# A change to a kernel

A Trainium2 kernel in raw Bass. Each change is traced through the code before it is run; then its result is given, and at the end why.

## The inputs

From the reference program:

~~~python
D_MODEL = 1024
BATCH = 1
SEQ = 512
DEPTH = 1
EPS = 1e-6
NEG_INF = -1e30
FORCE_SCORE = 1e4
N_BRANCH = 3
GMLP_WIDTH = 1024
GMLP_GROUPS = 4
GMLP_GROUP_DIM = GMLP_WIDTH // GMLP_GROUPS
GMLP_CHUNK = 128
NSA_HEADS = 16
NSA_KV_GROUPS = 4
NSA_HEAD_DIM = 64
NSA_HPG = NSA_HEADS // NSA_KV_GROUPS
NSA_Q_WIDTH = NSA_HEADS * NSA_HEAD_DIM
NSA_KV_WIDTH = NSA_KV_GROUPS * NSA_HEAD_DIM
CMP_BLOCK = 32
CMP_STRIDE = 16
CMP_HIDDEN = 256
SEL_BLOCK = 64
SEL_TOP_N = 16
WINDOW = 512
NSA_Q_CHUNK = 64
RNN_WIDTH = 1024
RNN_HEADS = 16
RNN_HEAD_DIM = RNN_WIDTH // RNN_HEADS
CONV_WIDTH = 4
LRU_C = 8.0
D_FF = -(-8 * D_MODEL // (3 * 256)) * 256
IN_SPLITS = (GMLP_WIDTH, GMLP_WIDTH, NSA_Q_WIDTH, 6 * NSA_KV_WIDTH, N_BRANCH * NSA_HEADS, RNN_WIDTH, RNN_WIDTH, N_BRANCH * D_MODEL)
D_IN = sum(IN_SPLITS)
DEPTH_2 = 2
ATT_PATTERNS = ((128, 1), (512, 4), (2048, 16))
N_ATT_GROUPS = 3
ATT_HEADS_PER_GROUP = 4
ATT_HEAD_DIM = 128
ATT_OUT = ATT_HEADS_PER_GROUP * ATT_HEAD_DIM
def setup_inputs(seed=0):
    out = dict(first_inputs(seed))
    for name, value in second_inputs(seed + 1).items():
        if name != "x":
            out[name + "_2"] = value
    return out
def setup_inputs(seed=0):
    import zlib
    import numpy as np
    out = dict(_drawn_inputs(seed))
    spreads = {}
    factors = {'gmlp_ln_g': 2.895,
     'gmlp_ln_b': 3.111,
     'nsa_pe_k': 8.0,
     'rnn_ba': 6.623,
     'rnn_bx': 4.555,
     'norm_w_2': 8.0,
     'b_ada_2': 8.0,
     'ret_gn_w_2': 8.0,
     'final_norm_w_2': 5.71}
    for name, (base, spread) in spreads.items():
        noise = np.random.default_rng([zlib.crc32(name.encode()), seed]).standard_normal(out[name].shape)
        drawn = base * np.exp(spread * noise) if base else spread * noise
        out[name] = __import__('jax').numpy.asarray(drawn.astype(out[name].dtype))
    for name, factor in factors.items():
        out[name] = (out[name] * factor).astype(out[name].dtype)
    return out
~~~

## The kernel

This version passes the check below. Parts that the changes do not touch are left out, as marked.

~~~python
import numpy as np
import concourse.bass as bass
from concourse import mybir
from contextlib import ExitStack
S = 512
D = 1024
KT = D // 128
TT = S // 128
D_FF = 2816
FT = D_FF // 128
EPS = 1e-6
NEG = -1e30
# ... lines 13 to 27 left out
R0 = 72
ALL = slice(0, 512)
# ... lines 30 to 34 left out
        self.sem, self.step, self.n, self.at = sem, step, 0, {}
# ... lines 36 to 42 left out
    def by(self, *key):
        return self, self.at.get(key, 0) if Signal.counting else self.at[key]
# ... lines 45 to 47 left out
    def then_inc(self, sem, step):
        return self
# ... lines 50 to 64 left out
def f(ap):
    return ap.bitcast(F32)
# ... lines 67 to 69 left out
    return [[t[:, c] for t in tiles] for c in HALF]
def on(points, c):
# ... lines 72 to 77 stand in the diff
    if g == 0:
        return t.rearrange("p (i a r) -> p i r a", a=32, r=4)[:, x, ys[0]:ys[1], :]
    return t.rearrange("p (i a r) -> p r i a", a=32, r=4)[:, x, ys[0]:ys[1], :]
# ... lines 81 to 93 left out
    def __init__(self, name, sqs, acc, before=None, by="dve"):
        self.name, self.sqs, self.acc, self.before, self.by = name, sqs, acc, before, by
        self.summed, self.freed, self.tail = {0: None, 1: None}, {}, {0: [], 1: []}
        self.direct = KT - 1
class Split:
    def __init__(self, hi, lo, kt):
        self.hi, self.lo, self.kt = hi, lo, kt
        self.h, self.l = [(None, None)] * kt, [(None, None)] * kt
        self.spent, self.spent_k = None, {}
    def spent_at(self, k):
        return self.spent_k.get(k, self.spent)
class Tile:
    def __init__(self, s, k, x, h, l):
        self.s, self.k, self.x, self.h, self.l = s, k, x, h, l
        self.hi, self.lo, self.ends = x.hi[:, k, :], x.lo[:, k, :], k == 7
def program(nc, A, out):
# ... lines 110 to 112 left out
    def signal(name, step=1):
        signals.append(Signal(ctx.enter_context(nc.semaphore(name)), step))
        return signals[-1]
    def lane(name):
        return signal(name, 16)
    def at(name, kb, shape, dt=F32):
        return nc.alloc_sbuf_tensor_at(name, shape, dt, offset=base + int(round(kb * 1024)))
# ... lines 120 to 135 left out
    XR = at("XR", R0 + 112, [128, KT, 512])
# ... lines 137 to 173 left out
    PP = [at(f"PP{i}", R0 + 96 + 8 * i, [128, 2, 2, 512]) for i in range(3)]
# ... lines 175 to 185 left out
    mod = at("mod", 5, [128, 2, 24])
    s1 = at("s1", 5.25, [128, 2, 8])
    g4 = at("g4", 5.3125, [128, 2, 8])
# ... lines 189 to 193 left out
    Fhi = at("Fhi", R0, [128, FT, 512], F32R)
    Flo = at("Flo", R0 + 44, [128, FT, 512], F32R)
# ... lines 196 to 201 stand in the diff
    halfpi = at("halfpi", 5.5625, [128, 1])
    pos = at("pos", R0 + 76, [128, 512], I32)
# ... lines 204 to 216 left out
    PB = [at(f"PB{i}", R0 + 80 + 7.5 * i, [128, 1920]) for i in range(2)]
# ... lines 218 to 271 left out
    w_rounded = signal("w_rounded")
    act_norm, act_soft, act_cmp, act_rnn = signal("act_norm"), signal("act_soft"), signal("act_cmp"), signal("act_rnn")
    act_kqv, act_rg, act_gmlp, act_nsa = signal("act_kqv"), signal("act_rg"), signal("act_gmlp"), signal("act_nsa")
    act_merge, act_mod, act_o, act_ffn = signal("act_merge"), signal("act_mod"), signal("act_o"), signal("act_ffn")
    act_rot, act_att, act_ret, act_proj = signal("act_rot"), signal("act_att"), signal("act_ret"), signal("act_proj")
    ready0, dve_norm, dve_soft, dve_cmp = signal("ready0"), signal("dve_norm"), signal("dve_soft"), signal("dve_cmp")
    dve_rnn, dve_kqv, dve_rg, dve_gmlp = signal("dve_rnn"), signal("dve_kqv"), signal("dve_rg"), signal("dve_gmlp")
# ... lines 279 to 285 stand in the diff
            self.e, self.passed = e, {}
        def wait_ge(self, *points):
# ... lines 288 to 304 left out
        times = cmp_times = out_high = out_add = out_split = merge_gate = merge_b = merge_y = merge_branch = merge_split = nothing
# ... lines 306 to 311 left out
        def stream(self):
            self.src = [(A[x], i) for x in ("wa", "wb") for i in range(A[x].shape[0])]
# ... lines 314 to 320 stand in the diff
                self.free.append(x)
            return more[name]
# ... lines 323 to 326 left out
        def gone(self, slots):
            assert not any(self.slot[s] in slots for s in range(self.t // 8, self.sent))
            return [self.slot_free[x] for x in slots]
        def send(self, most=8):
            while self.sent < len(self.src) and self.free and most:
                most -= 1
# ... lines 333 to 344 stand in the diff
            self.send()
            self.old = self.sent
        def tile(self, calm=False):
            s, k = divmod(self.t, 8)
            if k == 0 and calm:
                self.cut_to(s)
            elif k == 0:
                self.pump()
                self.cut_to(s)
                for gen in list(self.beside):
                    if next(gen, None) is None:
# ... lines 356 to 367 stand in the diff
            if self.stays[x]:
                self.free.append(x)
        def later(self, gen):
            self.back.append([gen, 0])
            return self.back[-1]
# ... lines 373 to 382 left out
        def finish(self, task):
            if task in self.back:
                for _ in task[0]:
                    pass
                self.back.remove(task)
        def run(self, gen):
            for n in gen:
                self.tick(n or 1)
        def product(self, X, key, evac, kt=KT, singly=False):
            b = self.main.take()
            for k in range(kt):
                tile, ends = self.tile(), k == kt - 1
                names = [(*key, 0)] * ends + [("slab", tile.s)] * tile.ends + [(*key, "k", k)] * singly
                self.tile_sums(banks[b][:, :], tile, X, k, ALL, k == 0, ends, self.freed[b], names)
                if tile.ends:
                    self.slab_done(tile.s)
                if singly:
                    X.spent_k[k] = sums.by(*key, "k", k)
                if ends:
                    X.spent = sums.by(*key, 0)
                    self.freed[b] = evac(banks[b][:, :], sums.by(*key, 0), ALL)
                yield 1
        def product_t(self, X, key, width, spots, evac, tokens=lambda x, t: x[:, 128 * t:128 * t + 128]):
# ... lines 406 to 408 left out
            for k in range(KT):
                if k % per == 0:
                    s, slab, ready = self.whole()
                    hi, lo = (x[:, :, :].rearrange("p k n -> p (k n)") for x in (slab.hi, slab.lo))
                cols = slice(width * (k % per), width * (k % per) + width)
                for t, (b, c) in enumerate(spots):
# ... lines 415 to 423 left out
                    if t == most and k == KT - 1:
                        X.spent = sums.by(*key, t)
                    done += width
# ... lines 427 to 437 stand in the diff
                                kept[n, k] = self.tile(calm=True)
                    if before and n0 == 0:
                        before(h)
                    if h and deep > 1 and n0 == 0:
                        self.cut_to(self.cut + 1)
                    bank = [open_[h] if open_ else self.wide.take() for _, _, _, _, open_ in parts[n0:n0 + deep]]
                    for x, k in enumerate(parts[n0][1]):
                        for n in group:
                            X, ks, key, evac, open_ = parts[n]
                            if h == 0 and deep == 1:
                                kept[n, k] = self.tile(calm)
                            b, tile, ends = bank[n - n0], kept[n, k], k == ks[-1]
                            names = [(*key, c.start)] * ends + [("slab", tile.s)] * (h and tile.ends)
                            self.tile_sums(banks[b][:, 0:256], tile, X, k, c, k == ks[0] and not open_, ends, self.freed[b], names)
                            if h and tile.ends:
                                self.slab_done(tile.s)
# ... lines 454 to 462 stand in the diff
                                self.freed[b] = evac(banks[b][:, 0:256], sums.by(*key, c.start), c)
                if after:
                    after(h)
        def norm_add(self, N, k, x, x_ready, c, scale=1., by=None):
            hs, key = (0, 1) if c == ALL else (c.start // 256,), (N.name, k, c.start)
            if k == 0:
                self.square(N.acc[:, c], x, key, scale, None, [x_ready, N.before])
                for h in hs:
                    N.summed[h] = act_norm.by("square", *key)
                return act_norm.by("square", *key)
            i = k % len(N.sqs)
            q = N.sqs[i][:, c]
            self.square(q, x, key, scale, by, [x_ready, [N.freed.get((i, h)) for h in hs], N.before])
            done = (dve_norm if by else act_norm).by("square", *key)
            for h in hs:
                if k >= N.direct:
                    N.tail[h].append((i, done))
            if k < N.direct:
                self.add_square(N, N.acc[:, c], q, key, [done, [N.summed[h] for h in hs]])
                for h in hs:
                    N.summed[h] = N.freed[i, h] = (dve_norm if N.by == "dve" else pool_norm).by("add", *key)
            return done
        def norm_end(self, N, c, gap=1):
            h = c.start // 256
            b = self.wide.take()
            parts = [(N.acc, N.summed[h])] + [(N.sqs[i], done) for i, done in N.tail[h]]
            self.row_sums(N, h, banks[b][:, 0:2], parts, self.freed[b])
            small = rstds[:, 2 * h:2 * h + 2]
            self.root(N, h, banks[b][:, 0:2], small, self.rstds_free[h])
            self.freed[b] = [act_norm.by("root", N.name, h)]
            self.inverse(N, h, small)
            yield gap
            N.b = b = self.wide.take()
            self.held.add(b)
            N.r = banks[b][:, 0:256]
            self.row_spread(N, h, N.r, small, self.freed[b])
            N.m = norm_sums.by("spread", N.name, h)
            self.rstds_free[h] = N.m
# ... lines 501 to 507 stand in the diff
                who = (by or "pool") if odd else "dve"
                self.h_rest(N, k, c, hs[k % len(hs)], shift and shift(k), odd, who)
                done = (dve_norm if who == "dve" else pool_norm).by("rest", N.name, k, h)
                gone[k % len(hs)] = done
                self.H.h[k] = tuple(act_norm.by("h", N.name, k, i) if i <= h else None for i in range(2))
# ... lines 513 to 525 stand in the diff
            self.n_warm += 1
            self.warm(n, self.n_warm)
            self.freed[7] = [norm_sums.by("warm", self.n_warm)]
        def raw_input(self, h):
            for k in range(KT):
                self.gained(h, k)
# ... lines 532 to 540 stand in the diff
            for k in range(KT):
                self.norm_add(self.first, k, XR[:, k, c], x_in[2 * h + k // 4].by(0), c)
        def begin(self, h):
            c, N = HALF[h], self.first
            yield 17 if h else 9
            for n in self.norm_end(N, c, 4):
# ... lines 547 to 890 left out
        def evac_o(self, name, dst, N, g, o_ready, *before):
            def at_(n):
                def evac(o, done, c):
                    point = self.norm_add(N, n, o, done, c, scale=.5)
                    self.o_evac(name, dst, n, o, c, g, [done, before])
                    here = act_o.by(name, n, c.start)
                    for h in ((0, 1) if c == ALL else (c.start // 256,)):
                        o_ready[n, h] = here
                    return [point, here]
                return evac
# ... lines 901 to 923 stand in the diff
            tasks = []
            slots = self.extend(name, *slots_free)
# ... lines 926 to 933 stand in the diff
            def evac(o, done, c):
# ... lines 935 to 974 left out
        def attend(self, L, hh):
# ... lines 976 to 1002 left out
            def times(x, k):
# ... lines 1004 to 1029 left out
        def evac_turn(self, L, r, what, t, places, *points):
            def evac(o, done, c):
# ... lines 1032 to 1038 left out
                def parts():
# ... lines 1040 to 1110 left out
        def walk(self):
# ... lines 1112 to 1125 left out
            H = self.H = Split(each(Hhi), each(Hlo), KT)
# ... lines 1127 to 1180 left out
            for u in range(len(SUBS) + 2):
# ... lines 1182 to 1185 left out
                parts = [(self.filler, 8 if 16 <= u < 18 else (4, 4, 3, 3)[u // 4] if u < 16 else 4)]
# ... lines 1187 to 1198 left out
            Y = Split(each(Yhi), each(Ylo), KT)
# ... lines 1200 to 1224 left out
            o_ready, x_ready = {}, {}
            evac = self.evac_o("O", O, n_post, 0, o_ready, y_split)
            for n in range(3):
# ... lines 1228 to 1236 stand in the diff
                self.first_gated(i)
# ... lines 1238 to 1247 stand in the diff
            self.beside.clear()
            F.h = [(act_ffn.by("f", n),) * 2 for n in range(FT)]
            F.l = [(dve_ffn.by("f", n),) * 2 for n in range(FT)]
            f_done = dve_ffn.by("f", FT - 1)
            o_ready, x_ready = {}, {}
# ... lines 1253 to 1269 left out
            def x_chain(h, H_free, o_ready=o_ready, x_ready=x_ready):
# ... lines 1271 to 1273 left out
            for L in range(2):
                x_ready, x_parts, x_chain, x_free, layer_free = self.layer(L, H, x_ready, x_parts, x_chain, x_free, layer_free)
# ... lines 1276 to 1278 left out
            tasks = []
# ... lines 1280 to 1283 left out
        def raw(self, i, x, o, done, c):
            self.raw_evac(i, x, o, done, c)
            return [act_ffn.by("raw", i, x, c.start)]
        def evac_gate(self, n, norm_done):
            def evac(o, done, c):
                self.ffn_gate(n, o, done, norm_done)
                return [dve_ffn.by("gate", n)]
            return evac
# ... lines 1292 to 1296 left out
        def rotations(self, norm_done):
# ... lines 1298 to 1300 left out
            for i, (period, bits, count) in enumerate(((8192 * np.pi, 6, 9), (2 * np.pi, 10, 5), (2 * np.pi, 10, 5))):
                self.angle_turns(i, period)
                rest = period
                for _ in range(count):
# ... lines 1305 to 1307 left out
                    part = np.round(rest / unit) * unit
                    self.angle_part(float(part))
                    rest -= part
                    yield 6
            self.angle_end()
        def layer(self, L, H, x_ready, x_parts, x_chain, x_slots_free, layer_free):
            self.main.which = [0, 1]
            before = layer_free()
# ... lines 1316 to 1323 stand in the diff
            self.load_dilated(L, begun)
            self.q_free, self.k_free, self.v_free = [begun, begun], [begun, begun], [begun, begun]
# ... lines 1326 to 1329 left out
            for hh in range(4):
                i2 = hh % 2
                v_free = self.v_free[i2]
                if hh:
# ... lines 1334 to 1340 stand in the diff
                self.run(self.product(H, ("bv", L, hh, 0), self.turned_to(L, hh, 0, v_free)))
                self.run(self.product(H, ("za", L, hh), self.silu(("za", L, hh), YAT[:, hh, :], begun)))
                while self.turns:
                    self.finish(self.turns.pop(0))
                if task:
                    self.finish(task)
# ... lines 1347 to 1367 left out
            RS = Split(each(RShi), each(RSlo), KT)
# ... lines 1369 to 1391 left out
            x_ready = {}
# ... lines 1393 to 1395 left out
            def x_chain(h, H_free):
                if L:
                    yield from self.last(h, N, x_ready, RS.spent)
                    return
                c = HALF[h]
# ... lines 1401 to 1407 stand in the diff
    ROWS = slice(0, 64), slice(64, 128)
    WIDTH = (128, 256, 256, 256, 256, 256, 256, 256)
    START = [sum(WIDTH[:n]) for n in range(8)]
# ... lines 1411 to 1413 left out
    def sub(u):
        slot = u % 3
# ... lines 1416 to 1425 left out
    class Sp(Order):
        def load_start(self):
            self.e.dma_start(par[:, :], A["par"]).then_inc(*par_in(0))
        def load_x(self, i):
            c, ks = HALF[i // 2], slice(4 * (i % 2), 4 * (i % 2) + 4)
            self.e.dma_start(XR[:, ks, c], A["x"][:, ks, c]).then_inc(*x_in[i](0))
# ... lines 1432 to 1441 left out
        def load_slab(self, s, x, dram, i, free):
            self.wait_ge(free)
            self.e.dma_start(x.raw[:, :, :], dram[i]).then_inc(*x.come(s))
        def load_gmlp(self):
            self.wait_ge(sums.by("gate", 7, 1))
            self.e.dma_start(wst[:, :, :], A["wst"]).then_inc(*wst_in(0))
            self.e.dma_start(bs[:, :, :].rearrange("p g t -> p (g t)"), A["bs"].broadcast_to([128, 512])).then_inc(*bs_in(0))
# ... lines 1449 to 1476 left out
    class Pe(Order):
# ... lines 1478 to 1572 left out
        def times(self, u, s, k, ob, bank_free):
# ... lines 1574 to 1662 left out
    class Act(Order):
        def put(self, o, a, func=ACT.Copy, **kw):
            return self.e.activation(o, a, func, **kw)
# ... lines 1666 to 1769 left out
        def exps(self, u, n):
            slot, width = u % 3, 128 * (SUBS[u][1] + 1)
            mn, l, r = sub(u)
            dst = PP[slot][:, n // 2, n % 2, 0:width]
            self.wait_ge(dve_nsa.by("least", u, n))
            self.put(dst, dst, ACT.Exp, scale=-1., bias=mn[:, n:n + 1], accum_out=l[:, n:n + 1]).then_inc(*act_nsa("exp", u, n))
        def high_part(self, key, src, hi, points):
            self.wait_ge(*points, dve_gmlp.by("ya", KT - 1), dve_rg.by("yc", KT - 1))
            self.put(hi, src).then_inc(*act_nsa("high", *key))
# ... lines 1779 to 1794 left out
        def merge_y(self, br, n, o, done):
            before = dve_merge.by("part", br, n - 2) if n > 1 else dve_merge.by("part", 0, KT + n - 2) if br else [
                turned_.by("pt", len(SUBS) - 1, 3), self.pt_free, act_nsa.by("y", 15), pool_nsa.by("y", 15)]
            self.wait_ge(done, before)
# ... lines 1799 to 1807 left out
        def o_evac(self, name, dst, n, o, c, g, points):
            self.wait_ge(ready0.by("gh"), *points)
# ... lines 1810 to 1816 stand in the diff
            self.wait_ge(dve_ffn.by("up", i))
            self.put(Fhi[:, i, :], f2[i][:, :]).then_inc(*act_ffn("f", i))
        def ffn_gate(self, n, o, done, norm_done):
            self.wait_ge(done, dve_ffn.by("gate", n - 2), norm_done)
            self.put(th[n % 2][:, :], o, ACT.Tanh, scale=.5).then_inc(*act_ffn("tanh", n))
        def ffn_up(self, n, o, done, norm_done):
            self.wait_ge(dve_ffn.by("up", n), norm_done, [act_rot.by("cos"), act_rot.by("sin")] if n >= 16 else None)
            self.put(Fhi[:, n, :], f2[n % 2][:, :]).then_inc(*act_ffn("f", n))
# ... lines 1825 to 1827 left out
            self.wait_ge(dve_rot.by("size"), act_rot.by("sin"))
            self.put(cos[:, :], ang_n[:, :], ACT.Sin, scale=-1., bias=halfpi[:, :]).then_inc(*act_rot("cos"))
# ... lines 1830 to 1838 stand in the diff
            k = kB[hh % 2][g]
            if g == 0:
# ... lines 1841 to 1845 left out
        def rows_split(self, key, t, hi, lo, b, points):
            self.wait_ge(*points)
            self.put(hi, banks[b][:, :].rearrange("p (t g n) -> p t g n", t=2, g=2)).then_inc(*act_att(*key, t))
# ... lines 1849 to 1858 left out
        def silu2(self, key, dst, o, points):
            self.wait_ge(*points)
            self.put(dst, o, ACT.Tanh, scale=.5).then_inc(*act_att(*key))
# ... lines 1862 to 1906 left out
    class Dve(Order):
        def tt(self, o, a, b, op):
            return self.e.tensor_tensor(o, a, b, op)
        def ts(self, o, a, s1_, s2_, op0, op1=None):
            if s2_ is None:
                return self.e.tensor_scalar(o, a, s1_, None, op0)
# ... lines 1913 to 1922 stand in the diff
            self.wait_ge(par_in.by(0))
            self.ts(gh[:, :], par[:, PAR["g_post_mix"]:PAR["g_post_mix"] + 24], .5, None, ALU.mult).then_inc(*ready0("gh"))
            self.ts(half[:, :], par[:, PAR["ba"]:PAR["ba"] + 16], .5, None, ALU.mult).then_inc(*ready0("half"))
        def gained(self, h, k):
            c = HALF[h]
            self.wait_ge(act_norm.by("raw", k, h))
            self.stt(Glo[k][:, c], XR[:, k, c], P("g_pre_mix", k), f(Ghi[k][:, c]), ALU.mult, ALU.subtract).then_inc(*dve_norm("raw", k, h))
# ... lines 1930 to 1940 left out
        def h_scaled(self, N, k, c, t, scale, points):
            self.wait_ge(*points)
            self.stt(t, XR[:, k, c], scale, N.r, ALU.mult, ALU.mult).then_inc(*dve_norm("scaled", N.name, k, c.start // 256))
        def h_rest(self, N, k, c, t, shift, odd, who):
# ... lines 1945 to 1948 left out
            if shift is not None:
                self.stt(Hlo[:, k, c], t, shift, f(Hhi[:, k, c]), ALU.add, ALU.subtract).then_inc(*dve_norm("rest", N.name, k, h))
            else:
                self.tt(Hlo[:, k, c], t, f(Hhi[:, k, c]), ALU.subtract).then_inc(*dve_norm("rest", N.name, k, h))
# ... lines 1953 to 2002 left out
        def cmp_keys(self, b, bank_free):
            self.wait_ge(cmp_sums.by("key"), dve_cmp.by("zero"))
            for g in range(4):
                dst = kc[64 * (g % 2):64 * (g % 2) + 64, g // 2, :].rearrange("p (s a n) -> p s a n", s=2, a=2)[:, :, g % 2, :]
# ... lines 2007 to 2010 left out
        def cmp_values(self, b, bank_free):
            self.wait_ge(cmp_sums.by("value"), dve_cmp.by("zero"), act_norm.by("h", "first", KT - 1, 1), pool_norm.by("rest", "first", KT - 1, 1))
            for g in range(4):
                a, o = 32 * (g % 2), banks[b][0:32, 64 * g:64 * g + 64]
                dst = vc[a:a + 32, g // 2, g % 2, :]
# ... lines 2016 to 2122 left out
        def least(self, u, n, b):
            slot, width = u % 3, 128 * (SUBS[u][1] + 1)
# ... lines 2125 to 2137 left out
        def low_part(self, key, src, hi, lo):
            self.wait_ge(act_nsa.by("high", *key))
            self.tt(lo, src, f(hi), ALU.subtract).then_inc(*dve_nsa("low", *key))
# ... lines 2141 to 2145 left out
        def ada_begin(self, l, free):
            self.wait_ge(act_mod.by("c", l))
            self.stt(cc[l][:, :], wm[l][2][:, :], 1., cc[l][:, :], ALU.add, ALU.mult).then_inc(*dve_mod("c", l))
        def ada_row(self, l, n):
            x = wm[l][n % 3][:, :]
            self.wait_ge(ada_in[n % 3].by(l, n), dve_mod.by("c", l))
            self.e.tensor_tensor_reduce(x, x, cc[l][:, :], .5, 0., ALU.mult, ALU.add, mod[:, l, n:n + 1]).then_inc(*dve_mod("row", l, n))
        def ada_end(self, l):
            self.wait_ge(dve_mod.by("row", l, 23))
            self.tt(mod[:, l, :], mod[:, l, :], par[:, PAR["b_ada"] + 24 * l:PAR["b_ada"] + 24 * l + 24], ALU.add).then_inc(*dve_mod("mod", l))
            self.wait_ge(dve_mod.now())
            self.stt(s1[:, l, :], mod[:, l, 8:16], 1., par[:, PAR["norm_w"] + 8 * l:PAR["norm_w"] + 8 * l + 8], ALU.add, ALU.mult).then_inc(
                *dve_mod("s1", l))
            self.ts(g4[:, l, :], mod[:, l, 16:24], .25, None, ALU.mult).then_inc(*dve_mod("g4", l))
# ... lines 2160 to 2162 left out
        def merge_split(self, br, k, free):
            src = (U, RG)[br]
            self.wait_ge(act_merge.by("y", br, k))
            self.tt(Ylo[:, k, :], src[:, k, :], f(Yhi[:, k, :]), ALU.subtract).then_inc(*dve_merge("y", br, k))
        def merge_branch(self, br, n, o, done):
            before = [dve_merge.by("m sum", br, n - 1) if n else dve_merge.by("m sum", 0, KT - 1) if br else None, dve_merge.by("b", n)]
            if n == 0 and br == 0:
                before += [turned_.by("pt", len(SUBS) - 1, 3), self.pt_free, act_nsa.by("y", 15), pool_nsa.by("y", 15)]
            self.wait_ge(done, act_merge.by("g", br, n), before)
            self.stt(tmp[:, :], G2[n % 2][:, :], 1., o, ALU.add, ALU.mult).then_inc(*dve_merge("part", br, n))
            self.wait_ge(dve_merge.now())
            self.tt(M[:, n, :], M[:, n, :], tmp[:, :], ALU.add).then_inc(*dve_merge("m sum", br, n))
            if br:
                self.wait_ge(act_merge.by("m", n))
# ... lines 2177 to 2187 stand in the diff
            self.wait_ge(dve_ffn.now(), act_ffn.by("raw", i, 1, 256))
            self.tt(f2[i][:, :], f1[i][:, :], f2[i][:, :], ALU.mult).then_inc(*dve_ffn("up", i))
            self.wait_ge(act_ffn.by("f", i))
            self.tt(Flo[:, i, :], f2[i][:, :], f(Fhi[:, i, :]), ALU.subtract).then_inc(*dve_ffn("f", i))
        def ffn_gate(self, n, o, done, norm_done):
            i = n % 2
            self.wait_ge(act_ffn.by("tanh", n), dve_ffn.by("up", n - 2))
            self.stt(f1[i][:, :], th[i][:, :], 1., o, ALU.add, ALU.mult).then_inc(*dve_ffn("gate", n))
        def ffn_up(self, n, o, done, norm_done):
            i = n % 2
            self.wait_ge(done, dve_ffn.by("gate", n), dve_ffn.by("f", n - 2))
            self.tt(f2[i][:, :], f1[i][:, :], o, ALU.mult).then_inc(*dve_ffn("up", n))
            self.wait_ge(act_ffn.by("f", n))
            self.tt(Flo[:, n, :], f2[i][:, :], f(Fhi[:, n, :]), ALU.subtract).then_inc(*dve_ffn("f", n))
        def angle_begin(self, norm_done):
            self.wait_ge(norm_done)
# ... lines 2204 to 2213 left out
        def angle_part(self, part):
            self.wait_ge(dve_rot.now())
            self.stt(ang[:, :], ang_n[:, :], -part, ang[:, :], ALU.mult, ALU.add).then_inc(*dve_rot("part", dve_rot.n))
# ... lines 2217 to 2219 left out
            self.wait_ge(dve_rot.now())
            self.stt(ang_n[:, :], ang[:, :], -1., ang[:, :], ALU.mult, ALU.max).then_inc(*dve_rot("size"))
# ... lines 2222 to 2231 stand in the diff
            k = kB[hh % 2][g]
            if g == 0:
                ins = self.tt(k[:, 1, c], o, f(k[:, 0, c]), ALU.subtract)
            else:
                hi, lo = (k[:, i, :].rearrange("p (r t) -> p r t", r=4)[:, :, c.start // 4:c.stop // 4] for i in range(2))
                ins = self.tt(lo, o.rearrange("p (t r) -> p r t", r=4), f(hi), ALU.subtract)
            ins.then_inc(*dve_att("k", L, hh, g, c.start))
        def rows_split(self, key, t, hi, lo, b, points):
            self.wait_ge(act_att.by(*key, t))
            self.tt(lo, banks[b][:, :].rearrange("p (t g n) -> p t g n", t=2, g=2), f(hi), ALU.subtract).then_inc(*dve_att(*key, t))
        def v_turn(self, L, hh, g, i, b, bank_free, points):
            hi, lo = value_rows(hh, g)
            self.wait_ge(act_att.by("vt", L, hh, g))
            self.tt(lo, banks[b][:, :].rearrange("p (s n) -> p s n", s=TT), f(hi), ALU.subtract).then_inc(*dve_att("vt", L, hh, g))
        def silu2(self, key, dst, o, points):
            self.wait_ge(act_att.by(*key))
            self.stt(dst, dst, 1., o, ALU.add, ALU.mult).then_inc(*dve_att(*key))
        def att_least(self, L, hh, n, b, first, p_free):
            i2, w = hh % 2, WIDTH[n]
            dst, mk, a = PB[i2][:, START[n]:START[n] + w], mB[:, START[n]:START[n] + w], stat[i2][:, n:n + 1]
            col = 0 if first else 256
            self.wait_ge(att_scored.by(L, hh, n | 1 if n < 4 else n), dilated_in.by(L), p_free)
            if n == 0 or n > 3:
                c1 = 128 if n == 0 else 256
                self.tt(dst, banks[b][:, c1:c1 + w], mk, ALU.add).then_inc(*dve_att("masked", L, hh, n))
                self.wait_ge(dve_att.now())
                mk = dst
            self.e.tensor_tensor_reduce(dst, banks[b][:, col:col + w], mk, -SC, 3e38, ALU.add, ALU.min, a).then_inc(*dve_att("least", L, hh, n))
        def att_join(self, L, hh):
# ... lines 2261 to 2263 left out
            for x in range(2):
                y = st[:, 32 + 32 * x:64 + 32 * x].rearrange("p (k x y) -> p k x y", k=2, x=4)
                self.wait_ge(act_att.by("exp", L, hh, 7))
                self.tt(y, own[:, :, 1 - x, :].unsqueeze(2).broadcast_to([128, 2, 4, 4]), E_, ALU.mult).then_inc(*dve_att("across", L, hh, x))
# ... lines 2268 to 2270 left out
            self.tt(A_, st[:, 0:8], st[:, 16:24], ALU.min).then_inc(*dve_att("both", L, hh))
# ... lines 2272 to 2274 left out
            self.tt(d, A_.unsqueeze(1).broadcast_to([128, 2, 8]), mine[:, :, 0, :], ALU.subtract).then_inc(*dve_att("less", L, hh))
# ... lines 2276 to 2321 left out
        def ret_decay(self, L, r, mb, b, af_free, a_free):
# ... lines 2323 to 2326 left out
            self.tt(aB[mb][1][:, 0:n], a[:, 0:n], f(aB[mb][0][:, 0:n]), ALU.subtract).then_inc(*dve_ret("a", L, r, mb))
# ... lines 2328 to 2333 left out
        def ret_aggr(self, L, r):
# ... lines 2335 to 2343 left out
            for t in range(TT):
                self.ts(oB[:, t, :], oB[:, t, :], ag[:, t, 0:1], rs[:, t:t + 1], ALU.subtract, ALU.mult).then_inc(*dve_ret("normed", L, r, t))
# ... lines 2346 to 2352 left out
        def proj_ret(self, L, n, o, done, W_free):
# ... lines 2354 to 2358 left out
            self.tt(WSlo[n], MB[n][:, :], f(WShi[n]), ALU.subtract).then_inc(*dve_proj("w", L, n))
        def att_split(self, L, k, free):
            self.wait_ge(act_proj.by("ya", L, k))
            self.tt(YSlo[:, k, :], YAT[:, k, :], f(YShi[:, k, :]), ALU.subtract).then_inc(*dve_proj("ya", L, k))
        def ret_split(self, L, k, free):
            self.wait_ge(act_proj.by("yr", L, k))
            self.tt(RSlo[:, k, :], ZR[k][:, :], f(RShi[:, k, :]), ALU.subtract).then_inc(*dve_proj("yr", L, k))
        def x_out(self, L, n, o, c, points):
            self.wait_ge(dve_mod.by("g4", L), *points)
            self.stt(XR[:, n, c], o, g4[:, L, n:n + 1], XR[:, n, c], ALU.mult, ALU.add).then_inc(*dve_proj("x", L, n, c.start))
        def final(self, h, k, c, N, points):
# ... lines 2370 to 2377 stand in the diff
            if N.by == "pool":
                self.wait_ge(*points)
                self.e.tensor_tensor(acc, acc, q, ALU.add).then_inc(*pool_norm("add", *key))
        def h_rest(self, N, k, c, t, shift, odd, who):
            h = c.start // 256
            if who == "pool":
                self.wait_ge(act_norm.by("shifted" if shift is not None else "h", N.name, k, h))
                self.e.tensor_tensor(Hlo[:, k, c], t, f(Hhi[:, k, c]), ALU.subtract).then_inc(*pool_norm("rest", N.name, k, h))
        def cmp_weights(self, gp, i):
# ... lines 2387 to 2389 left out
            self.e.tensor_tensor(c, c, r.unsqueeze(2).broadcast_to([128, 8, 32]), ALU.mult).then_inc(*pool_nsa("cmp", gp, i))
# ... lines 2391 to 2397 left out
        def out_split(self, u, v):
# ... lines 2399 to 2402 left out
            self.e.tensor_tensor(Ylo[y], ov[v % 2][:, :, :], f(Yhi[y]), ALU.subtract).then_inc(*pool_nsa("y", v))
# ... lines 2404 to 2410 left out
        def rotate_second(self, L, r, what, i, j, o, points):
            a, b_ = rot[0:2] if what == "q" else rot[2:4]
            self.wait_ge(dve_ret.by("sine", L, r, what))
            self.e.tensor_tensor(a[:, :], a[:, :], vfB[i][:, :], ALU.subtract).then_inc(*pool_ret("turned", L, r, what, 0))
# ... lines 2415 to 2457 left out
def layout(i):
    w = i["w_in"][0]
    at = np.cumsum([0, 1024, 1024, 1024] + [256] * 6 + [48, 1024, 1024, 3072]).tolist()
# ... lines 2461 to 2470 left out
    part = lambda x, n: tiles(x[:, 128 * n:128 * n + 128])
# ... lines 2472 to 2491 left out
        at = np.cumsum([0, 1536, 1536, 1536, 512] + [1024] * 6).tolist()
# ... lines 2493 to 2525 left out
    gap = np.arange(512)[None, :] - np.arange(128)[:, None]
# ... lines 2527 to 2566 left out
~~~

## The check

Each version is built for the chip and then run in the instruction-level simulator with its race detector on. The run must end, and the outputs must be finite and agree with the reference within bounds. A version can fail by a data race, a semaphore race, a deadlock, NaN or inf, wrong values, a read of memory that it has not written, or a refusal by the build. The simulator fills memory that was never written with NaN and refuses most reads of bytes that still belong to an earlier tile.

## Change 1, to the kernel above

~~~diff
--- before.py
+++ after.py
@@ -72,6 +72,15 @@
     return list(points) if c == ALL else points[c.start // 256]
 def near_places(x):
     return [((x, 4), (0, 4 - x))] + ([((0, x), (4 - x, 4))] if x else [])
+def query_places(g, c):
+    i0, i1 = c.start // 128, c.stop // 128
+    for x in range(i0, i1) if g == 0 else range(4):
+        for (b0, b1), (y0, y1) in near_places(x):
+            if g == 0:
+                yield x, (b0, b1), x - i0, (y0, y1)
+            elif max(y0, i0) < min(y1, i1):
+                y = max(y0, i0), min(y1, i1)
+                yield x, (b0 + y[0] - y0, b0 + y[1] - y0), x, (y[0] - i0, y[1] - i0)
 def queries(t, g, x, bs):
     return t[:, 128 * x + 32 * bs[0]:128 * x + 32 * bs[1]].rearrange("p (b a) -> p b a", a=32)
 def tokens(t, g, x, ys):
@@ -196,6 +205,7 @@
     th = [at(f"th{i}", R0 + 96 + 2 * i, [128, 512]) for i in range(2)]
     f1 = [at(f"f1{i}", R0 + 100 + 2 * i, [128, 512]) for i in range(2)]
     f2 = [at(f"f2{i}", R0 + 104 + 2 * i, [128, 512]) for i in range(2)]
+    raw_third = at("raw_third", R0 + 112, [128, 512])
     cos = at("cos", 3, [128, 512])
     sin = at("sin", 6, [128, 512])
     theta = at("theta", 5.5, [128, 1])
@@ -279,7 +289,7 @@
     dve_nsa, dve_merge, dve_mod, dve_o = signal("dve_nsa"), signal("dve_merge"), signal("dve_mod"), signal("dve_o")
     dve_ffn, dve_rot, dve_att, dve_ret = signal("dve_ffn"), signal("dve_rot"), signal("dve_att"), signal("dve_ret")
     dve_proj = signal("dve_proj")
-    w_rest, first_rest = signal("w_rest"), signal("first_rest")
+    w_rest, dve_rest = signal("w_rest"), signal("dve_rest")
     pool_norm, pool_nsa, pool_att, pool_ret = signal("pool_norm"), signal("pool_nsa"), signal("pool_att"), signal("pool_ret")
     class Order:
         def __init__(self, e):
@@ -314,7 +324,7 @@
             self.t, self.sent, self.cut, self.old = 0, 0, 0, 0
             self.slot, self.free = {}, list(ring)
             self.slot_free, self.stays = {x: [] for x in ring}, {x: True for x in ring}
-            self.parts, self.beside = {}, []
+            self.parts, self.rested, self.beside = {}, {}, []
         def extend(self, name, *points):
             for x in more[name]:
                 self.slot_free[x], self.stays[x] = list(points), True
@@ -333,12 +343,12 @@
                 x = self.slot[self.sent] = self.free.pop(0)
                 self.load_slab(self.sent, x, *self.src[self.sent], self.slot_free[x])
                 self.sent += 1
-        def cut_to(self, s, n=8):
+        def cut_to(self, s, n=8, by="pool"):
             while self.cut <= s and self.cut < self.sent:
                 for k in range(0, 8, n):
                     self.round_weights(self.cut, self.slot[self.cut], k, n)
-                    self.rest_weights(self.cut, self.slot[self.cut], k, n)
-                self.parts[self.cut] = n
+                    self.rest_weights(self.cut, self.slot[self.cut], k, n, by)
+                self.parts[self.cut], self.rested[self.cut] = n, dve_rest if by == "dve" else w_rest
                 self.cut += 1
         def pump(self):
             self.cut_to(min(self.old - 1, self.cut + 1))
@@ -356,12 +366,12 @@
                         self.beside.remove(gen)
             self.t += 1
             first = k - k % self.parts[s]
-            return Tile(s, k, self.slot[s], w_rounded.by(s, first), (w_rest if s > 1 else first_rest).by(s, first))
+            return Tile(s, k, self.slot[s], w_rounded.by(s, first), self.rested[s].by(s, first))
         def whole(self):
             tile = self.tile()
             self.t += 7
             n = self.parts[tile.s]
-            return tile.s, tile.x, [[w_rounded.by(tile.s, k), (w_rest if tile.s > 1 else first_rest).by(tile.s, k)] for k in range(0, 8, n)]
+            return tile.s, tile.x, [[w_rounded.by(tile.s, k), self.rested[tile.s].by(tile.s, k)] for k in range(0, 8, n)]
         def slab_done(self, s):
             x = self.slot[s]
             self.slot_free[x] = [sums.by("slab", s)]
@@ -427,11 +437,11 @@
                     if done >= 512:
                         done -= 512
                         yield 1
-        def halves(self, parts, before=None, after=None, deep=1, early=2, calm=False):
+        def halves(self, parts, before=None, after=None, deep=1, cuts=(), calm=False):
             kept, over = {}, 0
             for h, c in enumerate(HALF):
                 for n0 in range(0, len(parts), deep):
-                    group = range(n0, n0 + deep)
+                    group = range(n0, min(n0 + deep, len(parts)))
                     if h == 0 and deep > 1:
                         for n in group:
                             for k in parts[n][1]:
@@ -454,9 +464,9 @@
                                 self.old = self.sent
                                 self.send()
                                 over += 1
-                                if deep == 1 and over > early:
-                                    self.cut_to(self.cut, 4)
-                            if (x * deep + n) % 2:
+                                if over in cuts:
+                                    self.cut_to(self.cut, 4, cuts[over])
+                            if (x * len(group) + n) % 2:
                                 yield 1
                             if ends:
                                 X.spent = sums.by(*key, c.start)
@@ -501,7 +511,7 @@
         def norm_read(self, N, point):
             self.freed[N.b] = [point]
             self.held.remove(N.b)
-        def normed(self, c, N, x_ready, hs, scale, shift, H_free, *before, by=None, gap=0, odds=(4, 6)):
+        def normed(self, c, N, x_ready, hs, scale, shift, H_free, *before, by=None, pauses={}, odds=(4, 6)):
             gone = [None] * len(hs)
             h = c.start // 256
             def rest(k, odd):
@@ -513,13 +523,14 @@
                 old = self.H.l[k]
                 self.H.l[k] = (done, None) if h == 0 else (old[0], done)
             for k in range(KT):
-                if k == 2 and gap:
-                    yield gap
+                if k in pauses:
+                    yield pauses[k]
                 t = hs[k % len(hs)]
                 self.h_scaled(N, k, c, t, scale(k), [N.m, x_ready(k, c), gone[k % len(hs)], before])
                 if k:
                     rest(k - 1, k in odds)
                 self.h_rounded(N, k, c, t, shift and shift(k), [H_free, before])
+                self.emitted = k + 1
             self.norm_read(N, dve_norm.by("scaled", N.name, KT - 1, h))
             rest(KT - 1, True)
         def warm_up(self, n):
@@ -532,9 +543,9 @@
                 self.G.h[k] = (act_norm.by("raw", k, 0), act_norm.by("raw", k, 1))
                 self.G.l[k] = (dve_norm.by("raw", k, 0), dve_norm.by("raw", k, 1))
                 if h == 0 and k == 3:
-                    self.cut_to(0, 4)
+                    self.cut_to(0, 4, "dve")
             if h == 0:
-                self.cut_to(1, 4)
+                self.cut_to(1, 4, "dve")
         def squares(self, h):
             c = HALF[h]
             self.first.direct = 7 if h else 5
@@ -901,23 +912,24 @@
             return at_
         def onto(self, c, name, dst, o_ready, N1, N2, x_ready, *before):
             h = c.start // 256
-            for k in range(KT + 1):
-                if k < KT:
-                    self.o_times(name, dst, k, c, N1, [N1.m, o_ready[k, h]])
-                if k:
-                    self.x_add(name, dst, k - 1, c, before)
-                    x_ready[k - 1, h] = dve_o.by("x", name, k - 1, h)
-                    self.norm_add(N2, k - 1, XR[:, k - 1, c], x_ready[k - 1, h], c)
-            self.norm_read(N1, dve_o.by("times", name, KT - 1, h))
+            for k in range(0, KT, 2):
+                self.o_times(name, dst, k, c, N1, [N1.m, o_ready[k, h], o_ready[k + 1, h]])
+                self.x_add(name, dst, k, c, before)
+                for j in (k, k + 1):
+                    x_ready[j, h] = dve_o.by("x", name, k, h)
+                    self.norm_add(N2, j, XR[:, j, c], x_ready[j, h], c)
+            self.norm_read(N1, dve_o.by("times", name, KT - 2, h))
         def two_norms(self, h, name, dst, o_ready, N1, N2, x_ready, hs, scale, shift, H_free, *before):
             c = HALF[h]
-            yield 2 if h else 1
-            yield from self.norm_end(N1, c, 3 if h else 1)
+            yield 1
+            yield from self.norm_end(N1, c, 2)
+            N2.direct = 7 if h else 6
             self.onto(c, name, dst, o_ready, N1, N2, x_ready, *before)
-            yield 9 if h else 12
-            yield from self.norm_end(N2, c, 1 if h else 3)
-            yield from self.normed(c, N2, lambda k, c: x_ready[k, c.start // 256], hs, scale, shift, H_free, *before, gap=8)
-        def both(self, first_parts, next_parts, chain, name, *slots_free):
+            yield 12
+            yield from self.norm_end(N2, c, 2 if h else 3)
+            yield from self.normed(c, N2, lambda k, c: x_ready[k, c.start // 256], hs, scale, shift, H_free, *before,
+                                   pauses={} if h else {2: 5, 4: 2, 6: 1})
+        def both(self, first_parts, next_parts, chain, name, cuts, *slots_free):
             self.pump()
             self.ready_sqrt()
             self.wide.past(self.main.which)
@@ -926,8 +938,15 @@
             self.send()
             self.retire(slots)
             H_free = self.H.spent
-            self.run(self.halves(first_parts, after=lambda h: tasks.append(self.later(chain(h, H_free))), early=1))
-            self.run(self.halves(next_parts, before=lambda h: self.finish(tasks[h]), deep=4))
+            def before(h):
+                if h:
+                    self.finish(tasks[1])
+                    return
+                while self.emitted < 4:
+                    tasks[0][1] = next(tasks[0][0])
+            self.emitted = 0
+            self.run(self.halves(first_parts, after=lambda h: tasks.append(self.later(chain(h, H_free))), cuts=cuts))
+            self.run(self.halves(next_parts, before=before, deep=4))
             self.main.past([self.wide.which[(self.wide.turn - 1) % 8]])
             return self.gone(slots)
         def to_q(self, L, hh, g):
@@ -1228,9 +1247,9 @@
                 self.run(self.product(MS, ("o", n), evac(n)))
             norm_done = self.both(
                 [(MS, range(KT), ("o", n), evac(n), None) for n in range(3, KT)],
-                [(H, range(KT), ("raw", i, x), (lambda o, done, c, i=i, x=x: self.raw(i, x, o, done, c)), None) for i in range(2) for x in range(2)],
+                [(H, range(KT), ("raw", i, x), (lambda o, done, c, i=i, x=x: self.raw(i, x, o, done, c)), None) for i, x in ((0, 0), (0, 1), (1, 0), (1, 1), (2, 0))],
                 lambda h, H_free: self.two_norms(h, "O", O, o_ready, n_post, n_pre, x_ready, hu[h], lambda k: P("g_pre_ffn", k), None, H_free, x_again),
-                "f", Y.spent)
+                "f", {2: "pool", 3: "pool"}, Y.spent)
             norm_done += [H.h[KT - 1][1], H.l[KT - 1][1]]
             F = Split(each(Fhi), each(Flo), FT)
             for i in range(2):
@@ -1238,10 +1257,12 @@
             t_rot = self.later(self.rotations(norm_done))
             t_mod = self.modulation(1, norm_done)
             self.beside.append(t_mod)
+            self.ffn_gate(2, raw_third[:, :], act_ffn.by("raw", 2, 0, 256), norm_done)
             for n in range(2, FT):
                 if n == 16:
                     self.finish(t_rot)
-                self.run(self.product(H, ("fg", n), self.evac_gate(n, norm_done)))
+                if n > 2:
+                    self.run(self.product(H, ("fg", n), self.evac_gate(n, norm_done)))
                 self.run(self.product(H, ("fu", n), self.evac_up(n, norm_done)))
             for _ in t_mod:
                 pass
@@ -1316,8 +1337,8 @@
             self.q_free = self.k_free = [before, before]
             begun = self.both(x_parts,
                               [(H, range(KT), (t, L, 0, g), (self.to_k if t == "bk" else self.to_q)(L, 0, g), None)
-                               for t, g in (("bk", 0), ("bk", 1), ("bk", 2), ("bq", 0))],
-                              x_chain, f"a{L}", *x_slots_free)
+                               for t, g in (("bk", 0), ("bk", 1), ("bk", 2), ("bq", 0), ("bq", 1))],
+                              x_chain, f"a{L}", {2: "pool", 3: "pool"} if L else {2: "pool", 3: "pool", 4: "dve"}, *x_slots_free)
             x_free = dict(x_ready)
             begun += [H.h[KT - 1][1], H.l[KT - 1][1]]
             self.begun = begun
@@ -1334,7 +1355,7 @@
                     self.dilated_values(L, hh, H, v_free)
                 for g in range(3 if hh else 0):
                     self.run(self.product(H, ("bk", L, hh, g), self.to_k(L, hh, g)))
-                for g in range(0 if hh else 1, 3):
+                for g in range(0 if hh else 2, 3):
                     self.run(self.product(H, ("bq", L, hh, g), self.to_q(L, hh, g)))
                 if hh == 0:
                     self.dilated_values(L, hh, H, v_free)
@@ -1401,7 +1422,8 @@
                 yield 4 if h else 1
                 yield from self.norm_end(N, c)
                 yield from self.normed(c, N, lambda k, c: x_ready[k, c.start // 256], hC[h], lambda k: s1[:, 1, k:k + 1],
-                                       lambda k: mod[:, 1, k:k + 1], H_free, dve_mod.by("g4", 1), RS.spent)
+                                       lambda k: mod[:, 1, k:k + 1], H_free, dve_mod.by("g4", 1), RS.spent,
+                                       pauses={} if h else {4: 1})
             return x_ready, x_parts, x_chain, [RS.spent, dve_proj.by("w", L, KT - 1)], lambda: [WS.spent, RS.spent, YS.spent]
     SUBS = [(gp, i, pp, odd) for gp in range(2) for i in range(TT) for pp in range(2) for odd in range(2)]
     PAIRS = [(6, 0), (6, 256), (7, 0), (7, 256)]
@@ -1810,7 +1832,7 @@
             self.put(dst[:, n, c], o, ACT.Copy, scale=gh[:, g + n:g + n + 1]).then_inc(*act_o(name, n, c.start))
         def raw_evac(self, i, x, o, done, c):
             self.wait_ge(done)
-            self.put((f1, f2)[x][i][:, c], o).then_inc(*act_ffn("raw", i, x, c.start))
+            self.put((raw_third if i == 2 else (f1, f2)[x][i])[:, c], o).then_inc(*act_ffn("raw", i, x, c.start))
         def first_gated(self, i):
             self.wait_ge(act_ffn.by("raw", i, 0, 256))
             self.put(th[i][:, :], f1[i][:, :], ACT.Tanh, scale=.5).then_inc(*act_ffn("tanh", i))
@@ -1830,9 +1852,8 @@
         def to_queries(self, L, hh, g, o, done, c, free):
             hi = qB[hh % 2][g][0]
             self.wait_ge(done, free)
-            for x in range((c.stop - c.start) // 128 if g == 0 else 4):
-                for bs_, ys in near_places(x + c.start // 128):
-                    ins = self.put(queries(hi, g, x + c.start // 128, bs_), tokens(o, g, x, ys))
+            for part, bs_, x, ys in query_places(g, c):
+                ins = self.put(queries(hi, g, part, bs_), tokens(o, g, x, ys))
             ins.then_inc(*act_att("q", L, hh, g, c.start))
         def to_keys(self, L, hh, g, o, done, c, free):
             self.wait_ge(done, free)
@@ -1913,10 +1934,10 @@
             return self.e.tensor_scalar(o, a, s1_, s2_, op0, op1)
         def stt(self, o, a, s, b, op0, op1):
             return self.e.scalar_tensor_tensor(out=o, in0=a, scalar=s, in1=b, op0=op0, op1=op1)
-        def rest_weights(self, s, x, k, n):
-            if s < 2:
+        def rest_weights(self, s, x, k, n, by):
+            if by == "dve":
                 self.wait_ge(w_rounded.by(s, k))
-                self.tt(x.lo[:, k:k + n, :], x.raw[:, k:k + n, :], f(x.hi[:, k:k + n, :]), ALU.subtract).then_inc(*first_rest(s, k))
+                self.tt(x.lo[:, k:k + n, :], x.raw[:, k:k + n, :], f(x.hi[:, k:k + n, :]), ALU.subtract).then_inc(*dve_rest(s, k))
         def constants(self):
             self.e.memset(ones[:, :], 1.0).then_inc(*ready0("ones"))
             self.e.memset(eps[:, :], EPS).then_inc(*ready0("eps"))
@@ -2177,11 +2198,13 @@
                 self.tt(MSlo[:, n, :], M[:, n, :], f(MShi[:, n, :]), ALU.subtract).then_inc(*dve_merge("m", n))
         def o_times(self, name, dst, k, c, N1, points):
             self.wait_ge(*points)
-            self.tt(dst[:, k, c], dst[:, k, c], N1.r, ALU.mult).then_inc(*dve_o("times", name, k, c.start // 256))
+            x = dst[:, k:k + 2, c]
+            self.tt(x, x, N1.r.unsqueeze(1).broadcast_to([128, 2, 256]), ALU.mult).then_inc(*dve_o("times", name, k, c.start // 256))
         def x_add(self, name, dst, k, c, points):
             h = c.start // 256
             self.wait_ge(dve_o.by("times", name, k, h), *points)
-            self.tt(XR[:, k, c], XR[:, k, c], dst[:, k, c], ALU.add).then_inc(*dve_o("x", name, k, h))
+            x = XR[:, k:k + 2, c]
+            self.tt(x, x, dst[:, k:k + 2, c], ALU.add).then_inc(*dve_o("x", name, k, h))
         def first_gated(self, i):
             self.wait_ge(act_ffn.by("tanh", i))
             self.stt(f1[i][:, :], th[i][:, :], 1., f1[i][:, :], ALU.add, ALU.mult).then_inc(*dve_ffn("gate", i))
@@ -2222,10 +2245,8 @@
         def to_queries(self, L, hh, g, o, done, c, free):
             hi, lo = qB[hh % 2][g]
             self.wait_ge(act_att.by("q", L, hh, g, c.start))
-            for x in range((c.stop - c.start) // 128 if g == 0 else 4):
-                for bs_, ys in near_places(x + c.start // 128):
-                    ins = self.tt(queries(lo, g, x + c.start // 128, bs_), tokens(o, g, x, ys), f(queries(hi, g, x + c.start // 128, bs_)),
-                                  ALU.subtract)
+            for part, bs_, x, ys in query_places(g, c):
+                ins = self.tt(queries(lo, g, part, bs_), tokens(o, g, x, ys), f(queries(hi, g, part, bs_)), ALU.subtract)
             ins.then_inc(*dve_att("q", L, hh, g, c.start))
         def to_keys(self, L, hh, g, o, done, c, free):
             self.wait_ge(act_att.by("k", L, hh, g, c.start))
@@ -2370,8 +2391,8 @@
             self.wait_ge(*points)
             self.stt(fin_all[:, k, c], XR[:, k, c], P("fin", k), N.r, ALU.mult, ALU.mult).then_inc(*dve_o("final", h, k))
     class Pool(Order):
-        def rest_weights(self, s, x, k, n):
-            if s > 1:
+        def rest_weights(self, s, x, k, n, by):
+            if by == "pool":
                 self.wait_ge(w_rounded.by(s, k))
                 self.e.tensor_tensor(x.lo[:, k:k + n, :], x.raw[:, k:k + n, :], f(x.hi[:, k:k + n, :]), ALU.subtract).then_inc(*w_rest(s, k))
         def add_square(self, N, acc, q, key, points):
~~~

### Trace

1. Hunks in order.
- `query_places`: yields (part, block range, local x, token range) for g and c.
- `raw_third`: new SBUF buffer at `R0 + 112`, `[128, 512]` fp32, 2 KiB.
- `first_rest` becomes `dve_rest`; `rested` maps a slab to its semaphore.
- `cut_to`, `tile`, `whole`, `rest_weights`: the engine comes from `by`.
- `halves`: ragged last group, `cuts` map, yield parity by `len(group)`.
- `normed`: `pauses` and `self.emitted`.
- `raw_input`: its cuts go to "dve".
- `onto`, `o_times`, `x_add`: two k per instruction.
- `two_norms`: new pauses, and `N2.direct` of 6 or 7.
- `both`: for h = 0 `before` runs the chain only until four k are emitted.
- The walk: a fifth raw part (2, 0), `ffn_gate(2, raw_third...)`, and product fg 2 dropped.
- `layer`: ("bq", 1) moves into `both`. `x_chain`: `pauses`.
- `raw_evac`, and `to_queries` on Act and Dve.

2. `query_places`, g = 0, c = 256..512: i0 = 2, i1 = 4, so x is 2 and 3 and the local index is 0 and 1. These are the old values. For g = 1 over 0..512, i0 = 0 and i1 = 4, so each place keeps its whole range. For g = 1, second half, x = 1: place ((1,4),(0,3)) gives y = (2,3), b = (3,4), local (0,1). Place ((0,1),(3,4)) gives y = (3,4), b = (0,1), local (1,2). A 256-token tile gives i = 2 in `tokens`, so both are in range. For x = 3, place (0,1) has max(0,2) = 2 against 1 and is skipped, while (1,4) gives (2,4). Every query of the half is written once.

3. `raw_third` in bytes. `XR = at("XR", R0 + 112, [128, KT, 512])` spans R0+112 to R0+128 KiB. `raw_third = at("raw_third", R0 + 112, [128, 512])` spans R0+112 to R0+114. That is exactly `XR[:, 0, :]`. The neighbours end earlier: `f2` takes R0+104 to R0+108. Whether XR is live at that time is taken up in step 8.

4. Rest semaphores. `cut_to` sets `self.rested[self.cut]` beside `parts`, and exactly one engine acts for each `by`. Both wait `w_rounded.by(s, k)`, and the tile names the matching signal at the same first k. The slab's matmuls wait on the rest, and `slab_done` passes their completion to the next load, so `x.raw` is not reloaded under a DVE read. The slots behind the fifth held slab are in left-out lines (`more`, `ring`), so that count cannot be formed.

5. Ragged group: with five parts and deep 4, the groups are 0..3 and {4}. `open_` is None for all, and `bank[n - n0]` has one entry for n = 4. The slab of n = 4 is kept in h = 0 and released in h = 1. The stream order (1,1), (2,0), then fu 2 equals the old product order, and bq 0, bq 1, bq 2 likewise.

6. Does the shorter `before(0)` let PE read points not yet recorded? With pauses {2:5, 4:2, 6:1}, the loop leaves the chain at the k = 4 pause with emitted = 4. `H.l` is then new only for 0..2, since `rest(3)` comes with k = 4. The group yields at n = 1 and n = 3, so after the k = 0 matmuls two ticks have passed and the chain emits k = 4 and 5 with rests 3 and 4. One tick later, within k = 1, it emits 6 and 7 and the last rest. Index 3 is therefore refreshed before its matmuls, and 4 to 7 as well. With {4: 1} it happens sooner. The hidden body of `tick` is presumed to count as its name says.

7. Paired adds: `x = dst[:, k:k + 2, c]` is [128, 2, 256], and `N1.r.unsqueeze(1).broadcast_to([128, 2, 256])` is the single PSUM input, which VectorE may take. `o_ready[k]` and `o_ready[k + 1]` are both waited on. `x_add` waits on times k, which covers both, and `x_ready[j, h]` names the even key for both. `norm_read` uses KT - 2 = 6, the last one issued. Direct = 6 puts squares 6 and 7 in the tail, and `norm_end` sums both. These agree.

8. Is `XR[:, 0, :]` still needed when `raw_third` is written? In `both` the mixer's `onto` leaves x plus the mixer output in XR, and `h_scaled` reads `XR[:, k, c]` to make H. Then `raw_evac` for i = 2 does `self.put((raw_third if i == 2 ...)[:, c], o)` after the last matmul of the half. Trip c = 0..256 replaces `XR[:, 0, 0:256]` with raw gate sums, and trip c = 256..512 replaces the rest.
Later readers of XR are printed. `x_add` computes `self.tt(x, x, dst[:, k:k + 2, c], ALU.add)` with x = `XR[:, k:k + 2, c]`. `x_out` adds `o*g4` to `XR[:, n, c]`. `final` reads `XR[:, k, c]`. The caller of the FFN's chain is left out, but no printed line keeps the residual anywhere else, and nothing printed restores XR after the FFN starts. The `x_again` wait belongs to the mixer's add, before this write. So features 0..127 of every token carry the FFN's raw gate product in place of x.

9. Could this show first as a race? The ACT write waits `done`, the sums over all eight k. Those need H of k = 0, hence the DVE read of `XR[:, 0, c]`, and they need the norm, hence the square of it. The write is thus ordered after the earlier reads. Afterwards `ffn_gate` on Act waits `act_ffn.by("raw", 2, 0, 256)`, and the DVE gate waits for tanh 2. The next add on XR waits for the FFN output, whose matmuls contract over F, including part 2. All accesses are ordered. The bytes are written and finite, so neither a race nor NaN follows. XR and `raw_third` are both fixed-address allocations, a method the kernel uses throughout for overlapping buffers such as PP over XR, so the overlap alone stops no build.

10. The gate itself: `f1[0]` for n = 2 waits `dve_ffn.by("up", 0)`, and `th[0]` waits `dve_ffn.by("gate", 0)`. Gate 2 is therefore computed correctly, and only the residual is lost.

11. Weighing: the query, pairing and pause changes hold on the printed lines. The slot count for five kept slabs is unseen and only a possible trouble. The overwrite of `XR[:, 0, :]` happens on every schedule, is fully ordered, and replaces one eighth of the residual features, which then enter both later layers and the final norm. The forecast is a run that ends with finite but wrong outputs.

Verdict before the run: it gives wrong values (chance of passing: 4 in 100).

### Result

The version read memory that it had not written, or went out of bounds.

~~~text
RuntimeError: Attempt to read data for sbuf tensor XR_64 (id: 21) accessed memory that's potentially conflicting with
  - raw_third_190 (line 128, 
~~~

## Trying a fix

Step 8 found this fault, and step 11 named the overwrite. The message's `XR_64` is XR at `R0 + 112`; `raw_third_190` is the new 2 KiB buffer over `XR[:, 0, :]`. The simulator refused the later XR read instead of returning wrong values. The text is cut after "line 128,". A repair needs 2 KiB that is dead until gate 2.

~~~diff
--- before.py
+++ after.py
@@ -206,5 +206,4 @@
     f1 = [at(f"f1{i}", R0 + 100 + 2 * i, [128, 512]) for i in range(2)]
     f2 = [at(f"f2{i}", R0 + 104 + 2 * i, [128, 512]) for i in range(2)]
-    raw_third = at("raw_third", R0 + 112, [128, 512])
     cos = at("cos", 3, [128, 512])
     sin = at("sin", 6, [128, 512])
@@ -1244,4 +1243,5 @@
             o_ready, x_ready = {}, {}
             evac = self.evac_o("O", O, n_post, 0, o_ready, y_split)
+            self.raw_third = O[:, 4, :]
             for n in range(3):
                 self.run(self.product(MS, ("o", n), evac(n)))
@@ -1255,8 +1255,9 @@
             for i in range(2):
                 self.first_gated(i)
+            self.ffn_gate(2, self.raw_third, act_ffn.by("raw", 2, 0, 256), norm_done)
+            norm_done += [dve_ffn.by("gate", 2)]
             t_rot = self.later(self.rotations(norm_done))
             t_mod = self.modulation(1, norm_done)
             self.beside.append(t_mod)
-            self.ffn_gate(2, raw_third[:, :], act_ffn.by("raw", 2, 0, 256), norm_done)
             for n in range(2, FT):
                 if n == 16:
@@ -1833,5 +1834,5 @@
         def raw_evac(self, i, x, o, done, c):
             self.wait_ge(done)
-            self.put((raw_third if i == 2 else (f1, f2)[x][i])[:, c], o).then_inc(*act_ffn("raw", i, x, c.start))
+            self.put((self.raw_third if i == 2 else (f1, f2)[x][i])[:, c], o).then_inc(*act_ffn("raw", i, x, c.start))
         def first_gated(self, i):
             self.wait_ge(act_ffn.by("raw", i, 0, 256))
~~~

Each half of `O[:, 4, :]` is last read by that half's `x_add`, and the raw sums need the H made after it, so the write is ordered and XR stays whole. Rotations and modulation now also wait for gate 2. The offset of O is in a left-out line: the scratch `hu[1]` or parts 0 and 1 of Fhi or Flo could lie over it. The number of slots for five slabs is also unseen. A pass is somewhat more likely than not. Chance of passing: 62 in 100.

The patched version passed the check.

The run confirms that `O[:, 4, :]` can hold part (2, 0) until gate 2 and that five kept slabs fit. It cures the overwrite and keeps the whole change; the patched version was not run on a chip. The offset of O remained a guess at left-out lines. The added wait on gate 2 was not tested alone, so its need is not shown. As `norm_done` is one list, the later gates and all the products `fu` are handed that wait too, not only rotations and modulation.

## Why change 1 failed

The rule that decides is in the stated check: most reads of bytes that still belong to an earlier tile are refused. Here `raw_evac` had written the bytes as `raw_third`, and a later read named them as XR; the cut message does not say which read it was. Before the change no printed line of the FFN phase wrote over the residual, since `f2` ends at `R0 + 108`, below XR. By the code a chip would be harmed too (not run): block 0 of the residual would be replaced by gate products.

The trace in hindsight. Steps 3 and 8 found the real cause. What is false is step 11's "The forecast is a run that ends with finite but wrong outputs", and the verdict drawn from it. It rests on step 9: "The bytes are written and finite, so neither a race nor NaN follows", and the overlap "alone stops no build".

Both clauses of step 9 hold, yet they omit the check's own rule on bytes that belong to another tile. Step 9 took PP over XR as evidence that overlaps are tolerated. That overlap stands in the passing kernel, so it shows that fixed buffers may share an address, not that one may be read after another has written its bytes.

Step 8 had already shown that XR is read again with no printed write under its name between. Held against the check's wording, that gives a refused read, which stops the run before any output is compared. Step 11 then ranked wrong values first, although they could appear only after that read. Step 4's open question about the slot count is not a fault: the patched version keeps those lines and passes.

To carry over. When a new fixed-address buffer is written over one whose old contents are read again, forecast the simulator's refusal at that first read before any comparison of outputs, since it refuses most such reads, even if every access is ordered and every value finite.
